# A change to a kernel

A Trainium2 kernel in Tile. Each change is traced through the code before it is run; then its result is given, and at the end why.

## The inputs

From the reference program:

~~~python
D_MODEL = 1024
BATCH = 1
SEQ = 256
DEPTH = 1
CHUNK = 64
EPS = 1e-6
N_BRANCH = 2
CONV_DIM = D_MODEL
CONV_WIDTH = 3
SSM_EXPAND = 2
D_SSM = SSM_EXPAND * D_MODEL
SSM_HEAD_DIM = 64
SSM_HEADS = D_SSM // SSM_HEAD_DIM
SSM_GROUPS = 8
SSM_STATE = 128
SSM_CONV_WIDTH = 4
SSM_CONV_DIM = D_SSM + 2 * SSM_GROUPS * SSM_STATE
DT_MIN = 1e-3
DT_MAX = 1e-1
D_FF = 4 * D_MODEL
N_MOD = 6
HEAD_DIM = 64
FOX_HEADS = 8
DIFF_HEADS = 4
FOX_WIDTH = FOX_HEADS * HEAD_DIM
DIFF_WIDTH = DIFF_HEADS * 2 * HEAD_DIM
MIX_WIDTH = FOX_WIDTH + DIFF_WIDTH
IN_WIDTH = 3 * FOX_WIDTH + FOX_HEADS + 3 * DIFF_WIDTH
D_FF_2 = ((8 * D_MODEL // 3 + 255) // 256) * 256
BLOCK_Q = 128
_drawn_inputs = setup_inputs
def setup_inputs(seed=0):
    out = dict(first_inputs(seed))
    for name, value in second_inputs(seed + 1).items():
        if name != "x":
            out[name + "_2"] = value
    return out
def setup_inputs(seed=0):
    import zlib
    import numpy as np
    out = dict(_drawn_inputs(seed))
    spreads = {}
    factors = {'ssm_conv_b': 8.0,
     'd_skip': 7.037,
     'ssm_norm_w': 3.275,
     'ln1_g_2': 8.0,
     'ln2_g_2': 8.0,
     'b_f_2': 8.0,
     'fox_qk_g_2': 8.0,
     'diff_qk_g_2': 8.0,
     'diff_lam_2': 3.197,
     'diff_norm_g_2': 26.428}
    for name, (base, spread) in spreads.items():
        noise = np.random.default_rng([zlib.crc32(name.encode()), seed]).standard_normal(out[name].shape)
        drawn = base * np.exp(spread * noise) if base else spread * noise
        out[name] = __import__('jax').numpy.asarray(drawn.astype(out[name].dtype))
    for name, factor in factors.items():
        out[name] = (out[name] * factor).astype(out[name].dtype)
    return out
~~~

## The kernel

This version passes the check below. Parts that the changes do not touch are left out, as marked.

~~~python
from contextlib import ExitStack
import concourse.bass as bass
import concourse.tile as tile
from concourse import mybir
from concourse.masks import make_identity
from concourse._compat import with_exitstack
F32 = mybir.dt.float32
F32R = mybir.dt.float32r
AF = mybir.ActivationFunctionType
ALU = mybir.AluOpType
AX = mybir.AxisListType
D = 1024
S = 256
EPS = 1e-6
NEG = -1.0e30
LAM_INIT = 0.2
LOAD_AHEAD = 6
SPLIT_AHEAD = 2
RAW_BUFS = 4
W_BUFS = 3
PAIRS = 16
_DUMP = {}
def _d(nc, name, ap):
    if "on" in _DUMP:
        if ap.dtype == F32R:
            ap = ap.bitcast(F32)
        t = nc.dram_tensor("dbg_" + name, tuple(ap.shape), F32, kind="ExternalOutput").ap()
        nc.scalar.dma_start(t, ap)
        _DUMP[name] = tuple(ap.shape)
@with_exitstack
def tile_hybrid_blocks(ctx: ExitStack, tc: tile.TileContext, a: dict, out: bass.AP, dbg=None):
    nc = tc.nc
    PSUM = bass.MemoryType.PSUM
    const = ctx.enter_context(tc.tile_pool(name="const", bufs=1))
    raw_p = ctx.enter_context(tc.tile_pool(name="raw", bufs=RAW_BUFS))
    w_p = ctx.enter_context(tc.tile_pool(name="w", bufs=W_BUFS))
    pair_p = ctx.enter_context(tc.tile_pool(name="pair", bufs=PAIRS))
    ada_p = ctx.enter_context(tc.tile_pool(name="ada", bufs=1))
    dram_p = ctx.enter_context(tc.tile_pool(name="scr", bufs=1, space=bass.MemoryType.DRAM))
    ps_acc = ctx.enter_context(tc.tile_pool(name="psacc", bufs=4, space=PSUM))
    ps_mm = ctx.enter_context(tc.tile_pool(name="psmm", bufs=2, space=PSUM))
    ps_aux = ctx.enter_context(tc.tile_pool(name="psaux", bufs=2, space=PSUM))
    act, dve, pool, pe = nc.scalar.activation, nc.vector, nc.gpsimd, nc.tensor
    def pair(name, dt=F32):
        return pair_p.tile([128, 2, 256], dt, tag="pair", name=name)
    def aux(name):
        return ps_aux.tile([128, 512], F32, tag="aux", name=name)
    cur = {}
    def phase(name):
        st_ = ExitStack()
        cur["p"] = st_.enter_context(tc.tile_pool(name=name, bufs=1, reuse_waits="tile"))
        return st_
    def lpair(name, dt=F32):
        return cur["p"].tile([128, 2, 256], dt, tag="lp", name=name, bufs=cur["n"])
    def flat(t):
        return t.rearrange("p a b -> p (a b)")
    def split(f, name, mk=None):
        mk = mk or pair
        h = mk(name + "h", F32R)
        l = mk(name + "l", F32R)
        act(h, f, AF.Copy)
        dve.tensor_tensor(l, f, h.bitcast(F32), op=ALU.subtract)
        return h, l
    units = []
    def add_w(ap):
        units.append(("w", ap))
    def add_ada(ap, fn):
        units.append(("ada", ap, fn))
    st = {"load": 0, "split": 0, "use": 0}
    raws = {}
    splits = {}
    def do_load():
        i = st["load"]
        ap = units[i][1]
        kk, n = ap.shape[1], ap.shape[2]
        r = raw_p.tile([128, 2048], F32, tag="raw", name="raw")
        v = r[:, : kk * n].rearrange("p (k n) -> p k n", k=kk)
        nc.sync.dma_start(v, ap)
        raws[i] = v
        st["load"] += 1
    half_done = {}
    def do_split(part=None):
# ... lines 83 to 87 left out
        if part != 1:
            v = raws.pop(i)
            kk = v.shape[1]
            wh = w_p.tile([128, 2048], F32R, tag="wh", name="wh").rearrange("p (k n) -> p k n", k=kk)
            wl = w_p.tile([128, 2048], F32R, tag="wl", name="wl").rearrange("p (k n) -> p k n", k=kk)
            act(wh, v, AF.Copy)
            half_done[i] = (v, wh, wl)
        if part != 0:
# ... lines 96 to 99 left out
    def ahead(n_split):
        i = st["use"]
        ws = 0
        j = i
        while st["load"] < min(len(units), i + LOAD_AHEAD):
            do_load()
        while st["split"] < min(len(units), i + n_split):
            do_split()
            while st["load"] < min(len(units), st["split"] + LOAD_AHEAD):
                do_load()
    def skip_ada():
        while st["use"] < len(units) and units[st["use"]][0] == "ada":
            if st["split"] <= st["use"]:
                ahead(1)
            st["use"] += 1
    def get():
        skip_ada()
        ahead(1 + SPLIT_AHEAD)
        i = st["use"]
        st["use"] += 1
        return splits.pop(i)
    tasks = []
    clock = [0]
    def at(delay, fn):
        tasks.append((clock[0] + delay, fn))
    def tick():
        clock[0] += 1
        due = [t for t in tasks if t[0] <= clock[0]]
        tasks[:] = [t for t in tasks if t[0] > clock[0]]
        for _, fn in due:
            fn()
    def drain():
        while tasks:
            tick()
    def kview(w, r0, kk, c0, n):
        return w[r0 : r0 + kk * 128, c0 : c0 + n].rearrange("(k p) n -> p k n", p=128)
    w_in, w_in2 = a["w_in"][0], a["w_in_2"][0]
    GL, CB, CC, CX, Z, XS, BB, CM, DT = 0, 2048, 3072, 4096, 5120, 7168, 9216, 10240, 11264
    ident = const.tile([128, 128], F32, name="ident")
    make_identity(nc, ident)
    ones32 = const.tile([128, 32], F32, name="ones32")
    pool.memset(ones32, 1.0)
    nhalf = const.tile([128, 8], F32, name="nhalf")
    pool.memset(nhalf, -0.5)
    tri3 = const.tile([128, 3, 128], F32, name="tri3")
# ... lines 145 to 148 left out
    before = const.tile([128, 128], F32, name="before")
    pool.tensor_scalar(before, tri3[:, 0, :], 1.0, None, op0=ALU.subtract)
    def rstd(ss, n, mul, name):
        ms = const.tile([128, n], F32, tag="ms", name=name + "m", bufs=4)
        rs = const.tile([128, n], F32, tag="rs", name=name + "r", bufs=6)
        dve.tensor_scalar(ms, ss, mul, EPS, op0=ALU.mult, op1=ALU.add)
        pool.tensor_tensor(rs, ms, nhalf[:, :n], op=ALU.pow)
        return rs
# ... lines 157 to 159 left out
    def ada_acc_start(blk, sec):
        t = ada_p.tile([128, 2048], F32, tag="adaacc", name="adaacc", bufs=1)
        pool.memset(t, 0.0)
        b = a["b_ada" if blk == 0 else "b_ada_2"]
        nc.gpsimd.dma_start(t[0:1, :], b[:, sec * 2048 : (sec + 1) * 2048])
        acc_tiles[blk, sec] = t
    def ada_rows(blk, sec, mm):
        ps = aux("adaps")
        mm(ps)
        rows = ada_p.tile([128, 512], F32, tag="adarows", name="adarows", bufs=1)
        act(rows, ps, AF.Copy)
        gate = {1: 0, 2: 2}.get(sec)
        pt = aux("adapt").rearrange("p (i c) -> p i c", i=4)
        for i in range(4):
            pe.transpose(pt[:, i, :], rows[:, i * 128 : (i + 1) * 128], ident)
        cols = const.tile([128, 4, 4], F32, name=f"adacol{blk}{sec}")
        dve.tensor_copy(cols.rearrange("p j i -> p i j"), pt.rearrange("p i (j r) -> p i j r", r=32)[:, :, :, 0])
        ada_cols[blk, sec] = cols
        if gate is not None:
            scr = dram_p.tile([2, 512], F32, name=f"gscr{blk}{sec}")
            src = rows.rearrange("(j r) c -> j r c", r=32)[gate : gate + 2, 0, :]
            nc.gpsimd.dma_start(scr, src)
            ada_gate[blk, sec] = scr
    def gate_rows(blk, sec):
        g = cur["p"].tile([128, D], F32, tag="row", name="gate", bufs=2)
        nc.gpsimd.dma_start(g, ada_gate[blk, sec].rearrange("j c -> (j c)").partition_broadcast(128))
        return g
    def ada_units(blk, sec):
        w = a["w_ada" if blk == 0 else "w_ada_2"][0]
        def one(k):
            def fn(v):
                if k == 0:
                    ada_acc_start(blk, sec)
                t = acc_tiles[blk, sec]
                dve.scalar_tensor_tensor(t, v[:, 0, :], ccol[:, 8 * blk + k : 8 * blk + k + 1], t,
                                         op0=ALU.mult, op1=ALU.add)
                if k == 7:
                    at(2, lambda: ada_finish(blk, sec))
            return fn
        return [(kview(w, 128 * k, 1, sec * 2048, 2048), one(k)) for k in range(8)]
    def ada_finish(blk, sec):
        t = acc_tiles.pop((blk, sec))
        def mm(ps):
            for j in range(4):
                pe.matmul(ps[32 * j : 32 * j + 32, :], ones32, t[:, j * 512 : (j + 1) * 512], start=True, stop=True)
        ada_rows(blk, sec, mm)
# ... lines 206 to 242 left out
    FQ, FK, FV, FG, DQ, DK, DV = 0, 512, 1024, 1536, 1544, 2056, 2568
    qkv = [("fq", FQ), ("fk", FK), ("fv", FV), ("dq", DQ), ("dk", DK), ("dv", DV)]
    for _, c0 in qkv:
# ... lines 246 to 255 left out
    def norm_stats(xt, t, name):
        ss = const.tile([128, 1], F32, tag="ss", name=name + "ss", bufs=4)
        junk = cur["p"].tile([128, D], F32, tag="xn", name="junk", bufs=2)
        act(junk, xt[:, t, :], AF.Square, accum_out=ss)
        return ss
    def to_feature(xn, t, fs, g, sh):
        for kq in range(2):
# ... lines 263 to 266 left out
            for k in range(4):
                kk = 4 * kq + k
                dst = fs[kk // 2][:, kk % 2, t * 128 : (t + 1) * 128]
                if g is None:
                    (act(dst, ps[:, k, :], AF.Copy) if k % 2 else dve.tensor_copy(dst, ps[:, k, :]))
                elif k % 2:
                    act(dst, ps[:, k, :], AF.Identity, scale=g[:, kk : kk + 1], bias=sh[:, kk : kk + 1])
                else:
                    dve.tensor_scalar(dst, ps[:, k, :], g[:, kk : kk + 1], sh[:, kk : kk + 1], op0=ALU.mult, op1=ALU.add)
    def scaled(xt, t, rs):
        xn = cur["p"].tile([128, D], F32, tag="xn", name="xn", bufs=2)
        dve.tensor_scalar(xn, xt[:, t, :], rs, None, op0=ALU.mult)
        return xn
    def mod_cols(blk, which, ln):
        if which == 1:
            sh = ada_cols[blk, 0][:, 0:2, :]
            sc = ada_cols[blk, 0][:, 2:4, :]
        else:
            sh = ada_cols[blk, 1][:, 2:4, :]
            sc = ada_cols[blk, 2][:, 0:2, :]
        g = const.tile([128, 8], F32, name=f"g{blk}{which}")
        dve.scalar_tensor_tensor(g, sc.rearrange("p j i -> p (j i)"), 1.0, ln, op0=ALU.add, op1=ALU.mult)
        return g, sh.rearrange("p j i -> p (j i)")
    start = ExitStack()
    start.enter_context(tc.manual_schedule())
    ph = phase("start")
    rc = const.tile([24, 128], F32, name="rc")
    for i, nm in enumerate(("c", "c_2", "ln1")):
        nc.sync.dma_start(rc[8 * i : 8 * i + 8], a[nm][0].rearrange("(r q) -> r q", q=128))
    bias0 = ada_p.tile([128, 2048], F32, tag="adaacc", name="bias0", bufs=1)
    dve.memset(bias0, 0.0)
    a0 = []
    x0 = cur["p"].tile([128, 2, D], F32, tag="xtok", name="x0")
    nc.sync.dma_start(x0, a["x"][0].rearrange("(t p) d -> p t d", p=128))
    for k in range(8):
        if k < 2:
            t = raw_p.tile([128, 2048], F32, tag="raw", name="a0")
        else:
            t = cur["p"].tile([128, 2048], F32, tag="a0", name="a0", bufs=6)
        nc.sync.dma_start(t, kview(a["w_ada"][0], 128 * k, 1, 0, 2048)[:, 0, :])
        a0.append(t)
        if k == 5:
            nc.sync.dma_start(bias0[0:1, :], a["b_ada"][:, 0:2048])
    for _ in range(4):
# ... lines 311 to 313 left out
    cth = const.tile([128, 16], F32, name="cth")
    ccol = const.tile([128, 16], F32, name="ccol")
    csb = const.tile([128, 24], F32, name="csb")
    act(csb, pc_[:, :24], AF.Copy)
    act(cth, pc_[:, :16], AF.Tanh, scale=0.5)
    dve.scalar_tensor_tensor(ccol, cth, 1.0, csb[:, :16], op0=ALU.add, op1=ALU.mult)
    dve.tensor_scalar(ccol, ccol, 0.5, None, op0=ALU.mult)
    crep = const.tile([128, 8, 32], F32, name="crep")
# ... lines 322 to 326 left out
    def mm0(ps):
        for k in range(8):
            if k == 7:
                for j in range(4):
                    pe.matmul(ps[32 * j : 32 * j + 32, :], ones32, bias0[:, j * 512 : (j + 1) * 512], start=False, stop=False)
            for j in range(4):
                pe.matmul(ps[32 * j : 32 * j + 32, :], crep[:, k, :], a0[k][:, j * 512 : (j + 1) * 512],
                          start=(k == 0), stop=(k == 7))
# ... lines 335 to 340 left out
    for k in range(8):
# ... lines 342 to 344 left out
        else:
            dve.tensor_scalar(f, f, g1c[:, k : k + 1], sh1c[:, k : k + 1], op0=ALU.mult, op1=ALU.add)
        if k % 2:
            p = k // 2
            act(uh[p], us[p], AF.Copy)
    for p in range(4):
        (dve if p < 2 else pool).tensor_tensor(ul[p], us[p], uh[p].bitcast(F32), op=ALU.subtract)
# ... lines 352 to 355 left out
    r1 = const.tile([96, 128], F32, name="r1")
# ... lines 357 to 364 left out
    r2 = const.tile([128, 128], F32, name="r2")
    nc.sync.dma_start(r2, a["ssm_conv_w"][0].rearrange("t c -> (t c)").rearrange("(r q) -> r q", q=128))
    r3 = const.tile([5, 128], F32, name="r3")
# ... lines 368 to 371 left out
    wdt = const.tile([128, 8, 32], F32, name="wdt")
    nc.sync.dma_start(wdt, kview(w_in, 0, 8, DT, 32))
    wfg = const.tile([128, 8, 8], F32, name="wfg")
    nc.sync.dma_start(wfg, kview(w_in2, 0, 8, FG, 8))
    small = const.tile([32, 4], F32, name="small")
    nc.sync.dma_start(small[:, 0:1], a["dt_bias"].rearrange("o h -> h o"))
    nc.sync.dma_start(small[:, 1:2], a["a_log"].rearrange("o h -> h o"))
    bf = const.tile([8, 1], F32, name="bf")
    nc.sync.dma_start(bf, a["b_f_2"].rearrange("o h -> h o"))
    skc = const.tile([128, 16], F32, name="skc")
# ... lines 382 to 384 left out
    lamv = const.tile([128, 2, 2, 64], F32, name="lamv")
# ... lines 386 to 390 left out
    cols1 = const.tile([128, 96], F32, name="cols1")
    dve.tensor_copy(cols1, pr[:, :96])
    cwx = const.tile([128, 128], F32, name="cwx")
    act(cwx, pr[:, 128:256], AF.Copy, scale=0.5)
    gq = const.tile([128, 5], F32, name="gq")
    dve.tensor_copy(gq, pr[:, 256:261])
    def col(nm, n):
        return cols1[:, at_row[nm] : at_row[nm] + n]
    cbh = const.tile([128, 32], F32, name="cbh")
    dve.tensor_scalar(cbh, col("cbias", 32), 0.5, None, op0=ALU.mult)
    nwh = const.tile([128, 16], F32, name="nwh")
    dve.tensor_scalar(nwh, col("nw", 16), 0.5, None, op0=ALU.mult)
    halfc = {}
    for nm, lo in (("lo", 0), ("hi", 64)):
        t = const.tile([128, 1], F32, name="half" + nm)
        pool.memset(t, 1.0)
        pool.memset(t[lo : lo + 64], 0.5)
        halfc[nm] = t
    for p in range(4):
        _d(nc, f"u{p}", us[p])
        _d(nc, f"uh{p}", uh[p])
        _d(nc, f"ul{p}", ul[p])
    def xk(tiles):
        return lambda k: tiles[k // 2][:, k % 2, :]
    def ws_unit(w, ps, xh, xl, nk):
        wh, wl = w
        for j in range(2):
            for n, (ww, xx) in enumerate(((wh, xh), (wh, xl), (wl, xh))):
                for k in range(nk):
                    pe.matmul(ps[:, j, :], ww[:, k, j * 128 : (j + 1) * 128], xx(k),
                              start=(k == 0 and n == 0), stop=(k == nk - 1 and n == 2))
    def mmtile(name):
        return ps_mm.tile([128, 2, 256], F32, tag="mm", name=name)
    def halves(n, name):
        t = cur["p"].tile([128, 512], F32, tag=cur["tmp"], name=name, bufs=cur["n"])
        return t[:n, 0:S], t[:n, S : 2 * S]
    LOGC = [1.0 / (2 * k + 1) for k in range(9)]
    def log1p_exp_neg_abs(v, n, name):
        e, d = halves(n, name + "ed")
        z, p = halves(n, name + "zp")
        dve.scalar_tensor_tensor(e, v, -1.0, v, op0=ALU.mult, op1=ALU.min)
        act(e, e, AF.Exp)
        dve.tensor_scalar(d, e, 2.0, None, op0=ALU.add)
        dve.reciprocal(d, d)
        dve.tensor_tensor(z, e, d, op=ALU.mult)
        dve.tensor_tensor(d, z, z, op=ALU.mult)
        dve.tensor_scalar(p, d, LOGC[8], None, op0=ALU.mult)
        for k in range(7, 0, -1):
            dve.scalar_tensor_tensor(p, p, LOGC[k], d, op0=ALU.add, op1=ALU.mult)
        dve.scalar_tensor_tensor(p, p, 1.0, z, op0=ALU.add, op1=ALU.mult)
        return p
    def cums(tok, n, name):
        pc = aux(name + "pc")
        pe.matmul(pc[:, 0:n], before, tok[:, 0, :], start=True, stop=True)
        pe.matmul(pc[:, 32 : 32 + n], tri3[:, 0, :], tok[:, 1, :], start=True, stop=True)
        pe.matmul(pc[:n, 256:384], tok[:, 0, :], before, start=True, stop=True)
        pe.matmul(pc[:n, 384:512], tok[:, 1, :], tri3[:, 0, :], start=True, stop=True)
        ct = const.tile([128, 2, n], F32, name=name + "ct")
        dve.tensor_copy(ct, pc[:, 0:64].rearrange("p (t n) -> p t n", t=2)[:, :, :n])
        ch = halves(n, name + "ch")[0]
        dve.tensor_copy(ch, pc[:n, 256:512])
        scr = dram_p.tile([n, S], F32, name=name + "scr")
        nc.gpsimd.dma_start(scr, ch)
        return ct, scr
    def do_dt():
        ps = aux("dtps")
        for k in range(8):
            pe.matmul(ps[:32, :S], wdt[:, k, :], xk(us)(k), start=(k == 0), stop=(k == 7))
        v = halves(32, "dtv")[0]
        dve.tensor_scalar(v, ps[:32, :S], small[:, 0:1], None, op0=ALU.add)
        act(small[:, 2:3], small[:, 1:2], AF.Exp)
        p = log1p_exp_neg_abs(v, 32, "dt")
        dts = halves(32, "dts")[0]
        das = halves(32, "das")[0]
        dve.tensor_scalar(v, v, 0.0, None, op0=ALU.max)
        dve.scalar_tensor_tensor(dts, p, 2.0, v, op0=ALU.mult, op1=ALU.add)
        dve.tensor_scalar(das, dts, small[:, 2:3], -1.0, op0=ALU.mult, op1=ALU.mult)
        pt = aux("dtpt").rearrange("p (q t n) -> p q t n", q=2, t=2)
        for q, src in enumerate((dts, das)):
            for t in range(2):
                pe.transpose(pt[:, q, t, :32], src[:, t * 128 : (t + 1) * 128], ident[:32, :32])
        dtok = const.tile([128, 2, 2, 32], F32, name="dtok")
        dve.tensor_copy(dtok, pt[:, :, :, :32])
        ct, scr = cums(dtok[:, 1], 32, "cum")
        return dtok[:, 0], ct, scr
    ph = phase("ssd")
    e_p = cur["p"]
    cur["n"] = 24
    cur["tmp"] = "lp"
    xs_t, z_t, b_t, c_t, r_t, gl_t = {}, {}, {}, {}, {}, {}
    yh_t, yl_t = {}, {}
    cc_t, yc_h, yc_l = {}, {}, {}
    def load_r(g):
        r = e_p.tile([128, 4, S], F32, tag="R", name="R", bufs=2)
        nc.gpsimd.dma_start(r, cumscr[4 * g : 4 * g + 4, :].partition_broadcast(128))
        r_t[g] = r
    def xbc_evac(ps, tile0, dst):
        v = lpair("cv")
        for j in range(2):
            ti = tile0 + j
            act(v[:, j, :], ps[:, j, :], AF.Identity, scale=cwx[:, 96 + ti : 97 + ti], bias=cbh[:, ti : ti + 1])
        for j in range(2):
            ti = tile0 + j
            for d in range(1, 4):
                wc = cwx[:, 32 * (3 - d) + ti : 32 * (3 - d) + ti + 1]
                dve.scalar_tensor_tensor(v[:, j, d:], ps[:, j, : S - d], wc, v[:, j, d:], op0=ALU.mult, op1=ALU.add)
        th = lpair("th")
        act(th, v, AF.Tanh)
        dve.scalar_tensor_tensor(dst, th, 1.0, v, op0=ALU.add, op1=ALU.mult)
    def ssd1(g):
        bt = b_t[g // 2][:, g % 2, :]
        ct = c_t[g // 2][:, g % 2, :]
        ps = aux("scps")
        pe.matmul(ps[:, 0:256], bt[:, 0:128], ct, start=True, stop=True)
        pe.matmul(ps[:, 256:384], bt[:, 128:256], ct[:, 128:256], start=True, stop=True)
        x = xs_t[g]
        px = aux("xtps").rearrange("p (s f) -> p s f", s=2)
        for s in range(2):
            for j in range(2):
                pe.transpose(px[:, s, j * 128 : (j + 1) * 128], x[:, j, s * 128 : (s + 1) * 128], ident)
        r = r_t.pop(g)
        es = []
        for j in range(2):
            e = e_p.tile([128, 2, 384], F32, tag="E", name="E", bufs=4)
            for h in range(2):
                hh = 4 * g + 2 * j + h
                act(e[:, h, 0:256], r[:, 2 * j + h, :], AF.Relu, scale=-1.0, bias=cumt[:, 0, hh : hh + 1])
                act(e[:, h, 256:384], r[:, 2 * j + h, 128:256], AF.Relu, scale=-1.0, bias=cumt[:, 1, hh : hh + 1])
            act(e, e, AF.Exp, scale=-1.0)
            es.append(e)
        sm = e_p.tile([128, 384], F32, tag="SM", name="SM", bufs=2)
        dve.tensor_tensor(sm, ps[:, :384], tri3.rearrange("p a b -> p (a b)"), op=ALU.mult)
        xd = lpair("xd")
        dve.tensor_tensor(xd.rearrange("p s (h d) -> p s h d", h=4), px.rearrange("p s (h d) -> p s h d", h=4),
                          dtt[:, :, 4 * g : 4 * g + 4].unsqueeze(3).to_broadcast([128, 2, 4, 64]), op=ALU.mult)
        for e in es:
            dve.tensor_tensor(e, e, sm.unsqueeze(1).to_broadcast([128, 2, 384]), op=ALU.mult)
        if g + 2 < 8:
            load_r(g + 2)
        at(1, lambda: ssd2(g, es, xd))
    def ssd2(g, m, xd):
        ps = aux("yps").rearrange("p (j t) -> p j t", j=2)
# ... lines 533 to 541 left out
        for j in range(2):
            dve.scalar_tensor_tensor(y[:, j, :], x[:, j, :], skc[:, 2 * g + j : 2 * g + j + 1], ps[:, j, :],
                                     op0=ALU.mult, op1=ALU.add)
        y2 = lpair("y2")
        dve.tensor_tensor(y2, y, z_t.pop(g), op=ALU.mult)
        at(1, lambda: ssd3(g, y2))
    def ssd3(g, y2):
        ps = aux("y2t").rearrange("p (t f) -> p t f", t=2)
        for t in range(2):
            for j in range(2):
                pe.transpose(ps[:, t, j * 128 : (j + 1) * 128], y2[:, j, t * 128 : (t + 1) * 128], ident)
        ss = const.tile([128, 2], F32, tag="ss2", name="ss2", bufs=2)
        y3 = lpair("y3")
        for t in range(2):
            act(y3[:, t, :], ps[:, t, :], AF.Square, accum_out=ss[:, t : t + 1])
        rs = rstd(ss, 2, 1.0 / (4 * 256), "yn")
        for t in range(2):
            act(y3[:, t, :], ps[:, t, :], AF.Copy, scale=rs[:, t : t + 1])
        at(1, lambda: ssd4(g, y3))
    def ssd4(g, y3):
        ps = aux("y3t").rearrange("p (j t) -> p j t", j=2)
        for j in range(2):
            for t in range(2):
                pe.transpose(ps[:, j, t * 128 : (t + 1) * 128], y3[:, t, j * 128 : (j + 1) * 128], ident)
        h, l = lpair("yh", F32R), lpair("yl", F32R)
        for j in range(2):
            w = nwh[:, 2 * g + j : 2 * g + j + 1]
            act(h[:, j, :], ps[:, j, :], AF.Copy, scale=w)
            dve.scalar_tensor_tensor(l[:, j, :], ps[:, j, :], w, h[:, j, :].bitcast(F32), op0=ALU.mult, op1=ALU.subtract)
        yh_t[g], yl_t[g] = h, l
        _d(nc, f"y{g}", h)
    ssm_acc = []
    a_t = {}
    m_h, m_l = [], []
    for idx, (kind, i) in enumerate(plan_a):
        if idx == 3:
            dtt, cumt, cumscr = do_dt()
            load_r(0)
            load_r(1)
            _d(nc, "dtt", dtt)
            _d(nc, "cumt", cumt)
            _d(nc, "R0", r_t[0])
        w = get()
        if kind == "so":
            if not ssm_acc:
                ssm_acc = [ps_acc.tile([128, 2, 256], F32, tag="acc", name="ssmacc") for _ in range(4)]
            wh, wl = w
            for q in range(4):
                for j in range(2):
                    for k in range(2):
                        n0 = (2 * q + j) * 128
                        a_h, a_l = wh[:, k, n0 : n0 + 128], wl[:, k, n0 : n0 + 128]
                        xh, xl = yh_t[i][:, k, :], yl_t[i][:, k, :]
                        for n, (l_, r_) in enumerate(((a_h, xh), (a_h, xl), (a_l, xh))):
                            pe.matmul(ssm_acc[q][:, j, :], l_, r_,
                                      start=(i == 0 and j == 0 and k == 0 and n == 0),
                                      stop=(i == 7 and j == 1 and k == 1 and n == 2), skip_group_check=True)
            if i == 7:
                for q in range(4):
                    m = lpair("m")
                    dve.scalar_tensor_tensor(m, gl_t.pop(4 + q), 1.0, ssm_acc[q], op0=ALU.add, op1=ALU.mult)
                    dve.tensor_tensor(m, m, a_t.pop(q), op=ALU.add)
                    h, l = split(m, "m")
                    m_h.append(h)
                    m_l.append(l)
                    _d(nc, f"m{q}", m)
            tick()
            continue
        ps = mmtile(kind)
        if kind == "co":
            ws_unit(w, ps, xk(yc_h), xk(yc_l), 8)
        else:
            ws_unit(w, ps, xk(uh), xk(ul), 8)
        if kind in ("B", "C", "xs"):
            dst = lpair(kind)
            xbc_evac(ps, {"B": 16, "C": 24, "xs": 0}[kind] + 2 * i, dst)
            {"B": b_t, "C": c_t, "xs": xs_t}[kind][i] = dst
            _d(nc, f"{kind}{i}", dst)
        elif kind == "z":
            th = lpair("zth")
            act(th, ps, AF.Tanh, scale=0.5)
            zz = lpair("zz")
            dve.scalar_tensor_tensor(zz, th, 1.0, ps, op0=ALU.add, op1=ALU.mult)
            z_t[i] = zz
            at(1, lambda g=i: ssd1(g))
        elif kind == "cc":
            t = lpair("ccs")
            act(t, ps, AF.Copy)
            cc_t["cc"] = t
        elif kind == "cx":
# ... lines 632 to 635 left out
            for j in range(2):
                ti = 2 * i + j
                act(v[:, j, :], pr_[:, j, :], AF.Copy, scale=cw[:, 16 + ti : 17 + ti])
                for d in (1, 2):
                    wc = cw[:, 8 * (2 - d) + ti : 8 * (2 - d) + ti + 1]
                    dve.scalar_tensor_tensor(v[:, j, d:], pr_[:, j, : S - d], wc, v[:, j, d:], op0=ALU.mult, op1=ALU.add)
            cc_t["v"] = v
        elif kind == "cb":
            y = lpair("yc")
            dve.tensor_tensor(y, ps, cc_t.pop("v"), op=ALU.mult)
            yc_h[i], yc_l[i] = split(y, "yc", lpair)
            _d(nc, f"yc{i}", y)
        elif kind == "gl":
            th = lpair("glth")
            act(th, ps, AF.Tanh, scale=0.5)
            gl_t[i] = th
        elif kind == "co":
            t = lpair("am")
            dve.scalar_tensor_tensor(t, gl_t.pop(i), 1.0, ps, op0=ALU.add, op1=ALU.mult)
            a_t[i] = t
        tick()
    drain()
    ph.close()
    def tm_unit(w, accs, xh, xl, k0, first, last):
        wh, wl = w
        for t in range(2):
            for kk in range(2):
                lh, ll = xh(k0 + kk)[:, t * 128 : (t + 1) * 128], xl(k0 + kk)[:, t * 128 : (t + 1) * 128]
                for n, (l_, ww) in enumerate(((lh, wh), (lh, wl), (ll, wh))):
                    for c in range(2):
                        pe.matmul(accs[t][c], l_, ww[:, kk, c * 512 : (c + 1) * 512],
                                  start=(first and kk == 0 and n == 0), stop=(last and kk == 1 and n == 2))
    def new_acc():
        return [[ps_acc.tile([128, 512], F32, tag="acc", name="tmacc") for _ in range(2)] for _ in range(2)]
    def residual(accs, t, gate, xold, xnew):
        for c in range(2):
            sl = slice(c * 512, (c + 1) * 512)
            tmp = cur["p"].tile([128, 512], F32, tag="rtmp", name="rtmp", bufs=2)
            dve.tensor_tensor(tmp, accs[t][c], gate[:, sl], op=ALU.mult)
            dve.tensor_tensor(xnew[:, t, sl], tmp, xold[:, t, sl], op=ALU.add)
    def make_u(xt, blk, which, ln, rs_of, src=None):
        fs = [pair("f") for _ in range(4)]
        g, sh = mod_cols(blk, which, ln)
        for t in range(2):
            rs = rs_of(t)
            to_feature(scaled(xt if src is None else src, t, rs), t, fs, g, sh)
        hs, ls = [], []
        for f in fs:
            h, l = split(f, "f")
            hs.append(h)
            ls.append(l)
        return fs, hs, ls
    def plain_rs(xt):
        return lambda t: rstd(norm_stats(xt, t, "n"), 1, 1.0 / D, "n")
    xt_p = ctx.enter_context(tc.tile_pool(name="xtok", bufs=1, reuse_waits="tile"))
    x1 = xt_p.tile([128, 2, D], F32, name="x1")
# ... lines 692 to 703 left out
    drain()
    _d(nc, "x1", x1)
    _, u2h, u2l = make_u(x1, 0, 2, col("ln2", 8), plain_rs(x1))
    for p in range(4):
        _d(nc, f"uu{p}", u2h[p])
    ph.close()
    ph = phase("mlp1")
# ... lines 711 to 713 left out
    def down(i, n):
        h, l = hid.pop(i)
        tm_unit(get(), accs, lambda k: h[:, k, :], lambda k: l[:, k, :], 0, i == 0, i == n - 1)
        tick()
    for i in range(16):
# ... lines 719 to 733 left out
    fnb = cur["p"].tile([128, D], F32, tag="row", name="fnb", bufs=2)
# ... lines 735 to 742 left out
    for t in range(2):
# ... lines 744 to 746 left out
        dve.scalar_tensor_tensor(xf[:, t, :], xp[:, t, :], rs1, fnb, op0=ALU.mult, op1=ALU.mult)
        s2 = norm_stats(xf, t, "nb")
        rs2 = rstd(s2, 1, 1.0 / D, "nb")
        to_feature(scaled(xf, t, rs2), t, fs, g3, sh3)
    _d(nc, "xf", xf)
    for p in range(4):
        _d(nc, f"u3{p}", fs[p])
    u3h, u3l = [], []
    for f in fs:
        h, l = split(f, "f")
        u3h.append(h)
        u3l.append(l)
    ph.close()
    ph = phase("attn")
    at_p = cur["p"]
    cur["n"] = 5
    cur["tmp"] = "sm"
    dist = at_p.tile([128, S], F32, name="dist")
    pool.iota(dist, pattern=[[-1, S]], base=128, channel_multiplier=1, allow_small_or_imprecise_dtypes=True)
    fmask = at_p.tile([128, S], F32, name="fmask")
    pool.memset(fmask, 0.0)
    pool.affine_select(out=fmask[:, 128:256], in_=fmask[:, 128:256], pattern=[[-1, 128]], compare_op=ALU.is_ge,
                       fill=NEG, base=0, channel_multiplier=1)
    dbias = at_p.tile([128, 4, S], F32, name="dbias")
    for h in range(4):
        dve.scalar_tensor_tensor(dbias[:, h, :], dist, 2.0 ** (-8.0 * (h + 1) / 4), fmask, op0=ALU.mult, op1=ALU.subtract)
    lp = at_p.tile([128, 2, 64], F32, name="lp")
    lsum = at_p.tile([128, 2], F32, name="lsum")
    lam = at_p.tile([128, 1], F32, name="lam")
    dve.tensor_tensor(lp, lamv[:, :, 0, :], lamv[:, :, 1, :], op=ALU.mult)
    dve.tensor_reduce(lsum, lp, axis=AX.X, op=ALU.add)
    act(lsum, lsum, AF.Exp)
    dve.tensor_scalar(lam, lsum[:, 1:2], -1.0, LAM_INIT, op0=ALU.mult, op1=ALU.add)
    dve.tensor_tensor(lam, lam, lsum[:, 0:1], op=ALU.add)
    dng = at_p.tile([128, 1], F32, name="dng")
    dve.tensor_scalar(dng, gq[:, 4:5], 1.0 - LAM_INIT, None, op0=ALU.mult)
    def do_fg():
        ps = aux("fgps")
        for k in range(8):
            pe.matmul(ps[:8, :S], wfg[:, k, :], xk(fs)(k), start=(k == 0), stop=(k == 7))
        v, lf = halves(8, "fgv")
        dve.tensor_scalar(v, ps[:8, :S], bf, None, op0=ALU.add)
        p = log1p_exp_neg_abs(v, 8, "fg")
        dve.tensor_scalar(v, v, 0.0, None, op0=ALU.min)
        dve.scalar_tensor_tensor(lf, p, -2.0, v, op0=ALU.mult, op1=ALU.add)
        pt = aux("fgpt")
        for t in range(2):
            pe.transpose(pt[:, 8 * t : 8 * t + 8], lf[:, t * 128 : (t + 1) * 128], ident[:8, :8])
        ftok = at_p.tile([128, 2, 8], F32, name="ftok")
        dve.tensor_copy(ftok, pt[:, :16].rearrange("p (t n) -> p t n", t=2))
        ct, scr = cums(ftok, 8, "fcum")
        rb = at_p.tile([128, 8, S], F32, name="rb")
        nc.gpsimd.dma_start(rb, scr.partition_broadcast(128))
        nb0 = at_p.tile([128, 8, 128], F32, name="nb0")
        nb1 = rb
        for h in range(8):
            dve.scalar_tensor_tensor(nb0[:, h, :], rb[:, h, 0:128], ct[:, 0, h : h + 1], fmask[:, 128:256],
                                     op0=ALU.subtract, op1=ALU.subtract)
            dve.scalar_tensor_tensor(nb1[:, h, :], rb[:, h, :], ct[:, 1, h : h + 1], fmask,
                                     op0=ALU.subtract, op1=ALU.subtract)
        return nb0, nb1
    fbias = {}
    qkT, vtok = {}, {}
    def norm_qk(nm, ps, t):
        sq = at_p.tile([128, 512], F32, tag="sq", name="sq", bufs=1)
        act(sq, ps, AF.Square)
        ss = const.tile([128, 8], F32, tag="ss8", name="ss8", bufs=2)
        dve.tensor_reduce(ss, sq.rearrange("p (h d) -> p h d", h=8), axis=AX.X, op=ALU.add)
        rs = rstd(ss, 8, 1.0 / 64, "qk")
        qn = at_p.tile([128, 512], F32, tag="qn", name="qn", bufs=3)
        dve.tensor_tensor(qn.rearrange("p (h d) -> p h d", h=8), ps.rearrange("p (h d) -> p h d", h=8),
                          rs.unsqueeze(2).to_broadcast([128, 8, 64]), op=ALU.mult)
        gi = {"fq": 0, "fk": 1, "dq": 2, "dk": 3}[nm]
        dst = qkT[nm]
        def tr():
            pt = aux("qt").rearrange("p (k c) -> p k c", k=4)
            for k in range(4):
                pe.transpose(pt[:, k, :], qn[:, k * 128 : (k + 1) * 128], ident)
            act(dst[:, :, t * 128 : (t + 1) * 128], pt, AF.Copy, scale=gq[:, gi : gi + 1])
        at(1, tr)
    mx_h, mx_l = {}, {}
    def soft(q, k, p0, n, qt, bias):
        w = 128 if qt == 0 else 256
        pss = [aux("lg").rearrange("p (n w) -> p n w", w=w) for _ in range(2)]
        for i in range(n):
            for e in range(2):
                sl = slice(64 * e, 64 * e + 64)
                pe.matmul(pss[e][:, i, :], q[sl, p0 + i, qt * 128 : (qt + 1) * 128], k[sl, p0 + i, 0:w], start=True, stop=True)
        res = []
        for e in range(2):
            s = at_p.tile([128, 512], F32, tag="sm", name="sm", bufs=5).rearrange("p (n w) -> p n w", w=w)
            dve.scalar_tensor_tensor(s, pss[e], 0.125, bias(e), op0=ALU.mult, op1=ALU.subtract)
            mx = const.tile([128, n], F32, tag="mx", name="mx", bufs=4)
            dve.tensor_reduce(mx, s, axis=AX.X, op=ALU.max, negate=True)
            sm = const.tile([128, n], F32, tag="sums", name="sums", bufs=4)
            for i in range(n):
                act(s[:, i, :], s[:, i, :], AF.Exp, bias=mx[:, i : i + 1], accum_out=sm[:, i : i + 1])
            r = const.tile([128, n], F32, tag="rsum", name="rsum", bufs=10)
            dve.reciprocal(r, sm)
            res.append((s, r))
        return res
    def transposed(p0_, p1_, name):
        pt = aux(name)
        pe.transpose(pt[:, 0:128], p0_, ident)
        pe.transpose(pt[:, 128:256], p1_[:, 0:128], ident)
        pe.transpose(pt[:, 256:384], p1_[:, 128:256], ident)
        t = at_p.tile([128, 384], F32, tag="pts", name="pts", bufs=3)
        act(t, pt[:, :384], AF.Copy)
        return t
    fox0 = {}
    def fox(hp):
        q, k, v = qkT["fq"], qkT["fk"], vtok["fv"]
        nb0, nb1 = fbias["nb"]
        def scaled_soft(p0, n, qt, nb):
            sr = soft(q, k, p0, n, qt, lambda e: nb[:, 2 * p0 + e : 2 * (p0 + n) : 2, :])
            for s_, r_ in sr:
                dve.tensor_tensor(s_, s_, r_.unsqueeze(2).to_broadcast(list(s_.shape)), op=ALU.mult)
            return [s_ for s_, _ in sr]
        if hp == 0:
            fox0["s"] = scaled_soft(0, 4, 0, nb0)
        s0 = fox0["s"]
        s1 = scaled_soft(2 * hp, 2, 1, nb1)
        mx_h[hp], mx_l[hp] = pair("mxh", F32R), pair("mxl", F32R)
        for i in range(2):
            p = 2 * hp + i
            o = ps_acc.tile([128, 512], F32, tag="acc", name="fo")
            pts = [transposed(s0[e][:, p, :], s1[e][:, i, :], "fpt") for e in range(2)]
            for e in range(2):
                h = 2 * p + e
                pe.matmul(o[64 * e : 64 * e + 64, 0:256], v[:, 0, 64 * h : 64 * h + 64], pts[e][:, 0:256],
                          start=True, stop=False, skip_group_check=True)
            for e in range(2):
                h = 2 * p + e
                pe.matmul(o[64 * e : 64 * e + 64, 128:256], v[:, 1, 64 * h : 64 * h + 64], pts[e][:, 256:384],
                          start=False, stop=True, skip_group_check=True)
            hh, ll = mx_h[hp][:, i, :], mx_l[hp][:, i, :]
            act(hh, o[:, :256], AF.Copy)
            dve.tensor_tensor(ll, o[:, :256], hh.bitcast(F32), op=ALU.subtract)
    dout = {}
    def diff():
        q, k, v = qkT["dq"], qkT["dk"], vtok["dv"]
        dout[0] = ps_acc.tile([128, 4, 128], F32, tag="acc", name="do0")
        dout[1] = ps_acc.tile([128, 4, 128], F32, tag="acc", name="do1")
        def maps(h0, n, qt):
            w = 128 if qt == 0 else 256
            (s1, r1_), (s2, r2_) = soft(q, k, h0, n, qt, lambda e: dbias[:, h0 : h0 + n, 256 - w :])
            dve.tensor_scalar(r2_, r2_, lam, None, op0=ALU.mult)
            for i in range(n):
                dve.tensor_scalar(s2[:, i, :], s2[:, i, :], r2_[:, i : i + 1], None, op0=ALU.mult)
                dve.scalar_tensor_tensor(s1[:, i, :], s1[:, i, :], r1_[:, i : i + 1], s2[:, i, :],
                                         op0=ALU.mult, op1=ALU.subtract)
            return s1
# ... lines 899 to 908 left out
    def diff_out():
        for hp in range(2):
            mx_h[2 + hp], mx_l[2 + hp] = pair("mxh", F32R), pair("mxl", F32R)
        for t in range(2):
            o = dout[t]
            ss = const.tile([128, 4], F32, tag="ss4", name="ss4", bufs=2)
            on = at_p.tile([128, 4, 128], F32, tag="sm", name="on", bufs=5)
            for h in range(4):
                act(on[:, h, :], o[:, h, :], AF.Square, accum_out=ss[:, h : h + 1])
            rs = rstd(ss, 4, 1.0 / 128, "dn")
            dve.tensor_tensor(on, o, rs.unsqueeze(2).to_broadcast([128, 4, 128]), op=ALU.mult)
            pt = aux("dot").rearrange("p (k c) -> p k c", k=4)
            for h in range(4):
                pe.transpose(pt[:, h, :], on[:, h, :], ident)
            for hp in range(2):
                hh = mx_h[2 + hp][:, :, t * 128 : (t + 1) * 128]
                ll = mx_l[2 + hp][:, :, t * 128 : (t + 1) * 128]
                act(hh, pt[:, 2 * hp : 2 * hp + 2, :], AF.Copy, scale=dng)
                dve.scalar_tensor_tensor(ll, pt[:, 2 * hp : 2 * hp + 2, :], dng, hh.bitcast(F32), op0=ALU.mult, op1=ALU.subtract)
    for nm, _ in qkv:
        ps = [ps_mm.tile([128, 512], F32, tag="mm", name=nm) for _ in range(2)]
        for kb in range(2):
            wh, wl = get()
            for t in range(2):
                for k in range(4):
                    kk = 4 * kb + k
                    lh = xk(u3h)(kk)[:, t * 128 : (t + 1) * 128]
                    ll = xk(u3l)(kk)[:, t * 128 : (t + 1) * 128]
                    for n, (l_, ww) in enumerate(((lh, wh), (lh, wl), (ll, wh))):
                        pe.matmul(ps[t], l_, ww[:, k, :], start=(kk == 0 and n == 0), stop=(kk == 7 and n == 2))
            if kb == 0:
                tick()
        if nm == "fq":
            fbias["nb"] = do_fg()
        if nm in ("fv", "dv"):
            v = at_p.tile([128, 2, 512], F32, tag=nm, name=nm)
            for t in range(2):
                act(v[:, t, :], ps[t], AF.Copy)
            vtok[nm] = v
        else:
            qkT[nm] = at_p.tile([128, 4, S], F32, tag=nm, name=nm)
            for t in range(2):
                norm_qk(nm, ps[t], t)
        if nm == "fv":
            at(2, lambda: fox(0))
            at(4, lambda: fox(1))
        tick()
    drain()
    diff()
    diff_out()
    for p in range(4):
        _d(nc, f"mx{p}", mx_h[p])
    ph.close()
    ph = phase("b3")
    g3b = gate_rows(1, 1)
    accs = new_acc()
    for i in range(4):
        tm_unit(get(), accs, xk(mx_h), xk(mx_l), 2 * i, i == 0, i == 3)
        tick()
    drain()
    for t in range(2):
        residual(accs, t, g3b, xf, xf)
    _d(nc, "x2", xf)
    _, u4h, u4l = make_u(xf, 1, 2, col("ln2g2", 8), plain_rs(xf))
    ph.close()
# ... lines 974 to 976 left out
    for i in range(11):
# ... lines 978 to 982 left out
        sg = lpair("sg")
        dve.scalar_tensor_tensor(sg, th, 1.0, ps, op0=ALU.add, op1=ALU.mult)
        tick()
        w = get()
# ... lines 987 to 1005 left out
_INS = ["x", "c", "w_ada", "b_ada", "ln1", "ln2", "w_in", "conv_w", "ssm_conv_w", "ssm_conv_b", "dt_bias", "a_log", "d_skip",
# ... lines 1007 to 1009 left out
_OUTS = [((1, 256, 1024), "float32")]
def kernel(**inputs):
    import numpy as _np
    import concourse.bacc as _bacc
    import concourse.tile as _tile
    from concourse import mybir as _mybir
    from concourse.bass_utils import run_bass_kernel_spmd as _run
    nc = _bacc.Bacc("TRN2", target_bir_lowering=False, num_devices=1)
    arrays, args = {}, {}
    for name in _INS:
        arr = _np.ascontiguousarray(inputs[name])
        arrays[f"in_{name}_dram"] = arr
        args[name] = nc.dram_tensor(f"in_{name}_dram", arr.shape, _mybir.dt.from_np(arr.dtype), kind="ExternalInput").ap()
    outs = []
    for i, (shape, dtype) in enumerate(_OUTS):
        dt = _mybir.dt.from_np(_np.dtype(dtype))
        outs.append(nc.dram_tensor(f"out_{i}_dram", shape, dt, kind="ExternalOutput").ap())
    with _tile.TileContext(nc) as tc:
# ... lines 1028 to 1031 left out
~~~

## The check

Each version is built for the chip and then run in the instruction-level simulator with its race detector on. The run must end, and the outputs must be finite and agree with the reference within bounds. A version can fail by a data race, a semaphore race, a deadlock, NaN or inf, wrong values, a read of memory that it has not written, or a refusal by the build. The simulator fills memory that was never written with NaN and refuses most reads of bytes that still belong to an earlier tile. Tile gives a tile its slot at its first write; tiles of one tag take their slots in the order in which the code first writes them, while other ready work may be reordered; a deadlock over slots is found when the kernel is built.

## Change 1, to the kernel above

~~~diff
--- before.py
+++ after.py
@@ -425,33 +425,42 @@
         t = cur["p"].tile([128, 512], F32, tag=cur["tmp"], name=name, bufs=cur["n"])
         return t[:n, 0:S], t[:n, S : 2 * S]
     LOGC = [1.0 / (2 * k + 1) for k in range(9)]
-    def log1p_exp_neg_abs(v, n, name):
+    def log1p_exp_neg_abs(v, n, name, res):
         e, d = halves(n, name + "ed")
         z, p = halves(n, name + "zp")
         dve.scalar_tensor_tensor(e, v, -1.0, v, op0=ALU.mult, op1=ALU.min)
         act(e, e, AF.Exp)
         dve.tensor_scalar(d, e, 2.0, None, op0=ALU.add)
+        yield
         dve.reciprocal(d, d)
         dve.tensor_tensor(z, e, d, op=ALU.mult)
+        yield
         dve.tensor_tensor(d, z, z, op=ALU.mult)
         dve.tensor_scalar(p, d, LOGC[8], None, op0=ALU.mult)
         for k in range(7, 0, -1):
             dve.scalar_tensor_tensor(p, p, LOGC[k], d, op0=ALU.add, op1=ALU.mult)
+            if k % 3 == 0:
+                yield
         dve.scalar_tensor_tensor(p, p, 1.0, z, op0=ALU.add, op1=ALU.mult)
-        return p
-    def cums(tok, n, name):
+        res.append(p)
+        yield
+    def cums(tok, n, name, ct, scr):
         pc = aux(name + "pc")
         pe.matmul(pc[:, 0:n], before, tok[:, 0, :], start=True, stop=True)
         pe.matmul(pc[:, 32 : 32 + n], tri3[:, 0, :], tok[:, 1, :], start=True, stop=True)
         pe.matmul(pc[:n, 256:384], tok[:, 0, :], before, start=True, stop=True)
         pe.matmul(pc[:n, 384:512], tok[:, 1, :], tri3[:, 0, :], start=True, stop=True)
-        ct = const.tile([128, 2, n], F32, name=name + "ct")
         dve.tensor_copy(ct, pc[:, 0:64].rearrange("p (t n) -> p t n", t=2)[:, :, :n])
         ch = halves(n, name + "ch")[0]
-        dve.tensor_copy(ch, pc[:n, 256:512])
-        scr = dram_p.tile([n, S], F32, name=name + "scr")
+        act(ch, pc[:n, 256:512], AF.Copy)
         nc.gpsimd.dma_start(scr, ch)
-        return ct, scr
+    def spread(gen):
+        if next(gen, "end") != "end":
+            at(1, lambda: spread(gen))
+    dtok = const.tile([128, 2, 2, 32], F32, name="dtok")
+    dtt = dtok[:, 0]
+    cumt = const.tile([128, 2, 32], F32, name="cumt")
+    cumscr = dram_p.tile([32, S], F32, name="cumscr")
     def do_dt():
         ps = aux("dtps")
         for k in range(8):
@@ -459,20 +468,26 @@
         v = halves(32, "dtv")[0]
         dve.tensor_scalar(v, ps[:32, :S], small[:, 0:1], None, op0=ALU.add)
         act(small[:, 2:3], small[:, 1:2], AF.Exp)
-        p = log1p_exp_neg_abs(v, 32, "dt")
-        dts = halves(32, "dts")[0]
-        das = halves(32, "das")[0]
+        yield
+        res = []
+        yield from log1p_exp_neg_abs(v, 32, "dt", res)
+        dts, das = halves(32, "dts")
         dve.tensor_scalar(v, v, 0.0, None, op0=ALU.max)
-        dve.scalar_tensor_tensor(dts, p, 2.0, v, op0=ALU.mult, op1=ALU.add)
+        dve.scalar_tensor_tensor(dts, res[0], 2.0, v, op0=ALU.mult, op1=ALU.add)
         dve.tensor_scalar(das, dts, small[:, 2:3], -1.0, op0=ALU.mult, op1=ALU.mult)
+        yield
         pt = aux("dtpt").rearrange("p (q t n) -> p q t n", q=2, t=2)
         for q, src in enumerate((dts, das)):
             for t in range(2):
                 pe.transpose(pt[:, q, t, :32], src[:, t * 128 : (t + 1) * 128], ident[:32, :32])
-        dtok = const.tile([128, 2, 2, 32], F32, name="dtok")
         dve.tensor_copy(dtok, pt[:, :, :, :32])
-        ct, scr = cums(dtok[:, 1], 32, "cum")
-        return dtok[:, 0], ct, scr
+        yield
+        cums(dtok[:, 1], 32, "cum", cumt, cumscr)
+        load_r(0)
+        load_r(1)
+        _d(nc, "dtt", dtt)
+        _d(nc, "cumt", cumt)
+        _d(nc, "R0", r_t[0])
     ph = phase("ssd")
     e_p = cur["p"]
     cur["n"] = 24
@@ -575,12 +590,7 @@
     m_h, m_l = [], []
     for idx, (kind, i) in enumerate(plan_a):
         if idx == 3:
-            dtt, cumt, cumscr = do_dt()
-            load_r(0)
-            load_r(1)
-            _d(nc, "dtt", dtt)
-            _d(nc, "cumt", cumt)
-            _d(nc, "R0", r_t[0])
+            spread(do_dt())
         w = get()
         if kind == "so":
             if not ssm_acc:
@@ -780,32 +790,36 @@
     dve.tensor_tensor(lam, lam, lsum[:, 0:1], op=ALU.add)
     dng = at_p.tile([128, 1], F32, name="dng")
     dve.tensor_scalar(dng, gq[:, 4:5], 1.0 - LAM_INIT, None, op0=ALU.mult)
+    rb = at_p.tile([128, 8, S], F32, name="rb")
+    nb0 = at_p.tile([128, 8, 128], F32, name="nb0")
+    nb1 = rb
     def do_fg():
         ps = aux("fgps")
         for k in range(8):
             pe.matmul(ps[:8, :S], wfg[:, k, :], xk(fs)(k), start=(k == 0), stop=(k == 7))
         v, lf = halves(8, "fgv")
         dve.tensor_scalar(v, ps[:8, :S], bf, None, op0=ALU.add)
-        p = log1p_exp_neg_abs(v, 8, "fg")
+        res = []
+        yield from log1p_exp_neg_abs(v, 8, "fg", res)
         dve.tensor_scalar(v, v, 0.0, None, op0=ALU.min)
-        dve.scalar_tensor_tensor(lf, p, -2.0, v, op0=ALU.mult, op1=ALU.add)
+        dve.scalar_tensor_tensor(lf, res[0], -2.0, v, op0=ALU.mult, op1=ALU.add)
         pt = aux("fgpt")
         for t in range(2):
             pe.transpose(pt[:, 8 * t : 8 * t + 8], lf[:, t * 128 : (t + 1) * 128], ident[:8, :8])
         ftok = at_p.tile([128, 2, 8], F32, name="ftok")
         dve.tensor_copy(ftok, pt[:, :16].rearrange("p (t n) -> p t n", t=2))
-        ct, scr = cums(ftok, 8, "fcum")
-        rb = at_p.tile([128, 8, S], F32, name="rb")
+        ct = at_p.tile([128, 2, 8], F32, name="fct")
+        scr = dram_p.tile([8, S], F32, name="fscr")
+        cums(ftok, 8, "fcum", ct, scr)
         nc.gpsimd.dma_start(rb, scr.partition_broadcast(128))
-        nb0 = at_p.tile([128, 8, 128], F32, name="nb0")
-        nb1 = rb
+        yield
         for h in range(8):
             dve.scalar_tensor_tensor(nb0[:, h, :], rb[:, h, 0:128], ct[:, 0, h : h + 1], fmask[:, 128:256],
                                      op0=ALU.subtract, op1=ALU.subtract)
             dve.scalar_tensor_tensor(nb1[:, h, :], rb[:, h, :], ct[:, 1, h : h + 1], fmask,
                                      op0=ALU.subtract, op1=ALU.subtract)
-        return nb0, nb1
-    fbias = {}
+            if h == 3:
+                yield
     qkT, vtok = {}, {}
     def norm_qk(nm, ps, t):
         sq = at_p.tile([128, 512], F32, tag="sq", name="sq", bufs=1)
@@ -856,7 +870,6 @@
     fox0 = {}
     def fox(hp):
         q, k, v = qkT["fq"], qkT["fk"], vtok["fv"]
-        nb0, nb1 = fbias["nb"]
         def scaled_soft(p0, n, qt, nb):
             sr = soft(q, k, p0, n, qt, lambda e: nb[:, 2 * p0 + e : 2 * (p0 + n) : 2, :])
             for s_, r_ in sr:
@@ -939,7 +952,7 @@
             if kb == 0:
                 tick()
         if nm == "fq":
-            fbias["nb"] = do_fg()
+            spread(do_fg())
         if nm in ("fv", "dv"):
             v = at_p.tile([128, 2, 512], F32, tag=nm, name=nm)
             for t in range(2):
~~~

### Trace

1. The hunks in order.
 - `log1p_exp_neg_abs` becomes a generator with a `res` list. Its tiles are the same two `halves` tiles (tag `cur["tmp"]`: `lp` in ssd, `sm` with 5 slots in attn).
 - `cums` takes `ct` and `scr` from the caller, and the copy of `ch` out of PSUM moves from `dve` to `act`.
 - `spread(gen)` is new: it runs one segment and queues the next with `at(1, ...)`.
 - `dtok`, `dtt`, `cumt` and `cumscr` are made once, before `do_dt`.
 - `do_dt` becomes a generator; `dts` and `das` share one `lp` tile; both `load_r` calls move to its end.
 - At `idx == 3` the loop calls `spread(do_dt())`.
 - `rb`, `nb0` and `nb1 = rb` are made before `do_fg`, which becomes a generator with a yield before its head loop and one in it.
 - `fox` loses `nb0, nb1 = fbias["nb"]`, and the `fq` branch calls `spread(do_fg())`.

2. `spread` itself. `next(gen, "end")` gives None at a bare `yield`, and None differs from "end", so another segment is queued for `clock + 1`. When the generator is finished it gives "end" and nothing is queued. The first segment runs at the call, not at a tick. `yield from` passes the inner yields outward. No segment is lost: `drain` empties `tasks`.

3. The new `ch` copy: `act(ch, pc[:n, 256:512], AF.Copy)`. Its source is PSUM and its destination SBUF, both F32, on ScalarE. The Trainium skill's PSUM page lets ScalarE read PSUM. `pc[:n, 256:384]` and `pc[:n, 384:512]` are both written by matmuls above it. Legal.

4. `dts, das = halves(32, "dts")`: columns 0:256 and 256:512 of one tile. `das` is computed from `dts` into the other half, so they do not overlap. The transposes read `src[:, t*128:(t+1)*128]` of each half. Closed.

5. `do_dt` timing. Yields: after the `small` Exp (1), after `d` (2), after `z` (3), at k=6 (4), at k=3 (5), after `res.append` (6), after `das` (7), after the `dtok` copy (8). So there are nine segments: the first at `idx == 3`, then one per tick. The tick ending idx 3 runs segment 2, and the tick ending idx 10 runs segment 9 with `load_r(0)` and `load_r(1)`.

6. Does `ssd1(0)` come earlier? The z branch queues `ssd1(g)` with `at(1, ...)`, which runs at the tick ending that same iteration, and `ssd1` does `r_t.pop(g)`. A z unit before idx 10 would find no key 0, and `cumt` unwritten. `plan_a` is in lines left out, so the position of the first z unit is not settled here.

7. `do_fg` timing. Its yields: inside the generator after `d` (1), after `z` (2), at k=6 (3), at k=3 (4), after `res.append` (5); then after the `rb` DMA (6) and at `h == 3` (7). Segments:
 - seg1: logits, e, d.
 - seg2: reciprocal, z.
 - seg3: k=7, 6.
 - seg4: k=5, 4, 3.
 - seg5: k=2, 1 and the append.
 - seg6: lf, transposes, `cums`, `nc.gpsimd.dma_start(rb, ...)`.
 - seg7: heads 0..3 of nb0 and nb1.
 - seg8: heads 4..7.

8. Ticks from `spread(do_fg())`. Let the clock be T there, after fq's kb=0 tick.
 - End of fq: T+1, seg2.
 - fk kb=0: T+2, seg3. End of fk: T+3, seg4.
 - fv kb=0: T+4, seg5.
 - End of fv: T+5, seg6.
 - dq kb=0: T+6, seg7. End of dq: T+7, seg8.

9. When does `fox(0)` run? In the fv iteration, after the kb=0 tick, the clock is T+4. `at(2, lambda: fox(0))` makes it due at T+6 and `at(4, lambda: fox(1))` at T+8. So `fox(0)` falls on the same tick as seg7 and one before seg8.

10. Order inside T+6. Before the tick ending fv, `tasks` holds seg6 (T+5), `fox(0)` (T+6), `fox(1)` (T+8). At T+5 seg6 is taken out and run; it appends seg7 after both fox entries. At T+6, `due = [t for t in tasks if t[0] <= clock[0]]` keeps list order: `fox(0)`, then seg7. So `fox(0)` is traced before any head of `nb0` or `nb1` is written.

11. What does `fox(0)` read? With `hp == 0`, `scaled_soft(0, 4, 0, nb0)` gives the bias `nb[:, e:8:2, :]`: heads 0, 2, 4, 6 for e=0 and 1, 3, 5, 7 for e=1. That operand goes into `dve.scalar_tensor_tensor(s, pss[e], 0.125, bias(e), ...)`. The only writes of `nb0` in printed code are the head-loop lines in seg7 and seg8. `nb0` is `at_p.tile([128, 8, 128], F32, name="nb0")` with nothing filling it before. So all eight heads are read before a write. Even with the tie on T+6 reversed, heads 4..7 would still come only at T+7.

12. Could Tile's dependencies reorder the write in front? Dependencies come from trace order: a read followed by a write is a write-after-read, which holds the writes of seg7 behind the read. The tile has not even had its first write, so it has no slot. The old code ran `do_fg` in full at fq and therefore wrote nb0 long before fv.

13. The second read: `scaled_soft(0, 2, 1, nb1)` uses `rb[:, e:4:2, :]`. `rb` has been written by the seg6 DMA, but it holds raw cumulative sums, without the subtraction of `ct` and without `fmask`. That would give finite wrong values, later in `fox(0)` than the nb0 read. `fox(1)` at T+8 comes after seg8 and has proper nb1; but `fox0["s"]` is kept from `fox(0)`.

14. `sm` slots during this: seg1 takes v/lf and e/d, seg2 takes z/p, and seg6 takes `ch`: four of five. Nothing else of tag `sm` is written until `fox(0)`, by which time those four have had their last use in trace order. `fox(0)` keeps two tiles in `fox0["s"]` and takes two more. No slot cycle here.

15. Remaining names: `fct` and `fscr` are new, made in seg6 and written by `cums` before the head loop. `fbias` has no remaining printed user. Closed.

16. Weighing. The `plan_a` question in step 6 cannot be settled from the printed lines, and a key missing there would stop the build earlier. The fault of steps 9 to 11 follows from printed lines on every schedule: `fox(0)` reads all of `nb0` before its first write. The forecast is a read of memory that was never written. NaN spreading from it or wrong values from raw `rb` would only come behind it.

Verdict before the run: it reads memory that it has not written, or goes out of bounds (chance of passing: 4 in 100).

### Result

The version read memory that it had not written, or went out of bounds.

~~~text
RuntimeError: Attempt to read data for sbuf tensor nb0_6448 (id: 771) accessed memory that's potentially conflicting with
  - junk_6379 (line 258, id: 751)
  - xn_6385 (line 277, id: 754)
~~~

## Trying a fix

Steps 9 to 11 found this fault. `nb0_6448` (id 771) is that unwritten `nb0`; lines 258 and 277 belong to `junk_6379` and `xn_6385`, the earlier tiles on its bytes. The repair must trace `fox(0)` after T+7; a delay of 3 would still run ahead of segment 8.

~~~diff
--- before.py
+++ after.py
@@ -964,6 +964,6 @@
                 norm_qk(nm, ps[t], t)
         if nm == "fv":
-            at(2, lambda: fox(0))
-            at(4, lambda: fox(1))
+            at(4, lambda: fox(0))
+            at(6, lambda: fox(1))
         tick()
     drain()
~~~

`fox(0)` now falls on T+8, one tick after heads 4 to 7, and `fox(1)` on T+10, before the tick that ends `dv` and before `diff()`. Both reads find finished biases, and the spreading stays. The `sm` count does not grow: the four gate tiles end in segment 6. The remaining risk is an earlier-phase fault, such as wrong values from `do_dt`, that this message hid; the printed lines show none. Chance of passing: 88 in 100.

The patched version passed the check.

The pass confirms the order: all eight heads of `nb0` and `nb1` are traced by T+7, before `fox(0)` at T+8; the patched version was not run on a chip. It cures the fault by moving the consumers and keeps both generators. It gives up `fox(0)` at T+6 and `fox(1)` at T+8, each now two ticks later. Leaving `fox(1)` at T+8, where it would follow `fox(0)` in the list, was not tested; the order did not need its move. The try's "must" is too strict: a generator with fewer segments, whose head loop ends by T+5, would also put the writes ahead of `fox(0)` at T+6.

## Why change 1 failed

The deciding rule is Tile's: it derives dependencies from trace order, so it gives a read traced before its writes no wait for them. Before the change, `do_fg` ran whole in the `fq` iteration, and that call alone put every write ahead of `fox(0)`.

A chip would be harmed too (not run): by the code, the attention bias would be whatever bytes lay there.

The trace in hindsight. Steps 8 to 11 decided it, and their counts hold. Step 12's "has not even had its first write" fits the message: `nb0` had written none of its bytes, so at the read they still counted as those of earlier tiles. Step 16's "memory that was never written" fits `nb0` itself; the message speaks of bytes that earlier tiles hold.

Step 6 rested on the left-out `plan_a`; the patched version keeps `do_dt` at one segment per tick, so its pass shows that the first z unit comes late enough. Step 13's second fault, raw `rb` read as `nb1`, is absent from the patched version: the head loop is done at T+7.

To carry over. When a straight-line producer is cut into one-segment-per-tick pieces, count its segments against the tick of the first consumer, including list order on a shared tick, because Tile cannot order a read after a write that is traced later.
